# A change to a kernel

A Trainium2 kernel in raw Bass. Each change is traced through the code before it is run; then its result is given, and at the end why.

## The inputs

From the reference program:

~~~python
D_MODEL = 1024
BATCH = 1
SEQ = 1024
DEPTH = 1
DEC_BATCH = 1
DEC_SEQ = 64
PAST_LEN = 2048
CHUNK = 64
HEAD_DIM = 64
N_HEADS_A = 8
N_IDX_HEADS = 8
IDX_DIM = 64
TOPK_MAX = 256
N_HEADS_B = 8
N_KV_B = 2
GROUP_B = N_HEADS_B // N_KV_B
WINDOW = 128
WINDOW_CHUNKS = WINDOW // CHUNK
NUM_BUCKETS = 32
MAX_DISTANCE = 1024
D_FF = 4 * D_MODEL
EPS = 1e-6
Q_BLOCK = 128
NEG_INF = -1e30
WIDTH_A = N_HEADS_A * HEAD_DIM
WIDTH_B = N_HEADS_B * HEAD_DIM
SPLITS = (WIDTH_A, HEAD_DIM, HEAD_DIM, N_IDX_HEADS * IDX_DIM, IDX_DIM, N_IDX_HEADS,
          WIDTH_B, N_KV_B * HEAD_DIM, N_KV_B * HEAD_DIM, D_MODEL, D_MODEL)
IN_COLS = sum(SPLITS)
kernel_name = 'hybrid_stream_dsa_swa_step'
_drawn_inputs = setup_inputs
def setup_inputs(seed: int = 0) -> dict:
    key = jax.random.key(seed)
    ks = jax.random.split(key, 24)
    f32 = jnp.float32
    def nrm(k, shape, s):
        return jax.random.normal(k, shape, f32) * s
    w_c = min(WINDOW, PAST_LEN)
    return {
        'x_prompt': nrm(ks[0], (BATCH, SEQ, D_MODEL), 1.0),
        'x_sample': nrm(ks[1], (DEC_BATCH, DEC_SEQ, D_MODEL), 1.0),
        'cache_k_a': nrm(ks[2], (DEPTH, DEC_BATCH, PAST_LEN, HEAD_DIM), 1.0),
        'cache_v_a': nrm(ks[3], (DEPTH, DEC_BATCH, PAST_LEN, HEAD_DIM), 1.0),
        'cache_kidx': nrm(ks[4], (DEPTH, DEC_BATCH, PAST_LEN, IDX_DIM), 1.0),
        'cache_k_win': nrm(ks[5], (DEPTH, DEC_BATCH, w_c, N_KV_B, HEAD_DIM), 1.0),
        'cache_v_win': nrm(ks[6], (DEPTH, DEC_BATCH, w_c, N_KV_B, HEAD_DIM), 1.0),
        'c_prompt': nrm(ks[7], (BATCH, D_MODEL), 1.0),
        'c_sample': nrm(ks[8], (DEC_BATCH, D_MODEL), 1.0),
        'w_ada': nrm(ks[9], (DEPTH, D_MODEL, 6 * D_MODEL), 0.5 * D_MODEL ** -0.5),
        'b_ada': nrm(ks[10], (DEPTH, 6 * D_MODEL), 0.02),
        'g_norm1': 1.0 + nrm(ks[11], (DEPTH, D_MODEL), 0.05),
        'w_in': nrm(ks[12], (DEPTH, D_MODEL, IN_COLS), D_MODEL ** -0.5),
        'w_oa': nrm(ks[13], (DEPTH, WIDTH_A, D_MODEL), WIDTH_A ** -0.5),
        'w_ob': nrm(ks[14], (DEPTH, WIDTH_B, D_MODEL), WIDTH_B ** -0.5),
        'w_out': nrm(ks[15], (DEPTH, D_MODEL, D_MODEL), D_MODEL ** -0.5),
        'sinks': nrm(ks[16], (DEPTH, N_HEADS_B), 1.0),
        'rel_table': nrm(ks[17], (NUM_BUCKETS, N_HEADS_A + N_HEADS_B), 0.5),
        'g_norm2': 1.0 + nrm(ks[18], (DEPTH, D_MODEL), 0.05),
        'w_up': nrm(ks[19], (DEPTH, D_MODEL, D_FF), D_MODEL ** -0.5),
        'w_down': nrm(ks[20], (DEPTH, D_FF, D_MODEL), D_FF ** -0.5),
        'g_final': 1.0 + nrm(ks[21], (D_MODEL,), 0.05),
    }
def setup_inputs(seed=0):
    import zlib
    import numpy as np
    out = dict(_drawn_inputs(seed))
    spreads = {}
    factors = {'cache_k_a': 3.769,
     'cache_v_a': 3.176,
     'cache_kidx': 3.468,
     'sinks': 22.651,
     'rel_table': 4.677}
    for name, (base, spread) in spreads.items():
        noise = np.random.default_rng([zlib.crc32(name.encode()), seed]).standard_normal(out[name].shape)
        drawn = base * np.exp(spread * noise) if base else spread * noise
        out[name] = jnp.asarray(drawn.astype(out[name].dtype))
    for name, factor in factors.items():
        out[name] = (out[name] * factor).astype(out[name].dtype)
    return out
~~~

## The kernel

This version passes the check below. Parts that the changes do not touch are left out, as marked.

~~~python
from contextlib import ExitStack, contextmanager
import concourse.bass as bass
from concourse import mybir
F32 = mybir.dt.float32
F32R = mybir.dt.float32r
I32 = mybir.dt.int32
ALU = mybir.AluOpType
ACT = mybir.ActivationFunctionType
AX = mybir.AxisListType.X
P = 128
DM = 1024
SEQ = 1024
DEC = 64
PAST = 2048
CHUNK = 64
# ... lines 16 to 23 left out
IN_COLS = 4040
TOK = SEQ + DEC
KT = DM // P
NT = 9
# ... lines 28 to 30 left out
ACTW = KT * TOK
# ... lines 32 to 34 left out
T_QA, T_KV, T_QI, T_KI, T_QB, T_KB, T_VB, T_GATE, NTILE = 0, 4, 5, 9, 10, 14, 15, 16, 32
# ... lines 36 to 59 left out
class Count:
    def __init__(self, n=0):
        self.n = n
    def next(self, k=1):
        self.n = self.n + k
        return self.n
@contextmanager
def loop(eng, trips, per):
    start = {c: c.n for c in per}
    with eng.Fori(0, trips) as i:
        for c, k in per.items():
            c.n = start[c] + i * k
        yield i
    for c, k in per.items():
        c.n = start[c] + trips * k
def attention_units():
    units = []
    for br in "ab":
        for pair in range(4):
# ... lines 79 to 91 left out
    for n, u in enumerate(units + [None]):
        if u:
# ... lines 94 to 98 left out
            tiles = [(lane, kb) for lane in range(u["lanes"]) for kb in range(-(-u["w"] // P))]
            u["groups"] = []
            for k0 in range(0, len(tiles), 4):
                u["groups"].append((group, weighs[group % 2], tiles[k0:k0 + 4]))
# ... lines 103 to 111 left out
def hybrid_step(nc, x_prompt, x_sample, cache_k_a, cache_v_a, cache_kidx, cache_k_win, cache_v_win,
# ... lines 113 to 116 left out
    with ExitStack() as ctx:
        ARENA, ARENA_AT = 53200, 16512
        ctx.enter_context(nc.sbuf_tensor("arena", [P, ARENA], F32))
        def at(name, shape, dt, off):
            size = 1
            for s in shape[1:]:
                size *= s
            assert off + size <= ARENA, name
            return nc.alloc_sbuf_tensor_at(name, shape, dt, offset=ARENA_AT + 4 * off)
        A, B, C = 0, 2 * ACTW, 4 * ACTW
        W = 5 * ACTW
# ... lines 128 to 140 left out
        swap = keep("swap", [P, P])
# ... lines 142 to 151 left out
        w_tok = keep("w_tok", [P, NT, 8])
        row_sq = keep("row_sq", [P, NT])
        row_rstd = keep("row_rstd", [P, NT])
# ... lines 155 to 179 left out
        x_sq = at("x_sq", [P, DM], F32, B + 13312)
# ... lines 181 to 183 left out
        bias_rows = at("bias_rows", [16, RELS], F32, A)
        mod_rows = at("mod_rows", [2, 6 * DM], F32, C)
        x_tok = [at(f"x_tok{s}", [P, DM], F32, x_at) for s, x_at in
                 enumerate((C + 6144, C + 7168, B + 8192, B + 9216, z_out_at, z_out_at + 1024))]
        h_hi = at("h_hi", [P, KT, TOK], F32R, A)
        h_lo = at("h_lo", [P, KT, TOK], F32R, A + ACTW)
# ... lines 190 to 207 left out
        sign_dump = [at(f"sign_dump{s}", [P, SKEYS], F32, B + 12480 - s * SKEYS) for s in range(2)]
        kA_hi = at("kA_hi", [P, TOK], F32R, A)
        kA_lo = at("kA_lo", [P, TOK], F32R, A + 1088)
        kv_tok = at("kv_tok", [P, NT, P], F32, A + 2176)
        vb_tok = at("vb_tok", [P, NT, P], F32, A + 3328)
# ... lines 213 to 224 stand in the diff
        kAS_lo = at("kAS_lo", [P, PAST], F32R, B + ACTW + 2048)
        biasS = at("biasS", [P, SKEYS], F32, B + ACTW + 4096)
        tok_raw = at("tok_raw", [P, 4, TOK], F32, A + 8640)
        kA_raw = at("kA_raw", [P, TOK], F32, B)
        cacheA = at("cacheA", [P, 16, 2, HD], F32, B + 1088)
        kidx_tok = at("kidx_tok", [P, NT, P], F32, B + 3136)
        kb_tok = at("kb_tok", [P, NT, P], F32, B + 4288)
# ... lines 232 to 236 left out
        biasBS = at("biasBS", [P, 4, 3 * CHUNK], F32, A)
        vwin = at("vwin", [P, P], F32, A + 768)
        kwin_d = at("kwin_d", [P, 2, 2, HD], F32, A + 896)
        kB_raw = at("kB_raw", [P, 2, TOK], F32, A + 4480)
        m_hi = at("m_hi", [P, KT, TOK], F32R, A)
        m_lo = at("m_lo", [P, KT, TOK], F32R, A + ACTW)
        gate = [at(f"gate{s}", [P, 2, TOK], F32, C + 2 * TOK * s) for s in range(2)]
# ... lines 244 to 249 left out
        sq_sum = at("sq_sum", [P, TOK], F32, A)
        sq_tmp = at("sq_tmp", [P, 2, TOK], F32, A + 1088)
        rstd_b = at("rstd_b", [P, TOK], F32, A + 3264)
        h2_n = at("h2_n", [P, 2, TOK], F32, A + 4352)
        h2_f = at("h2_f", [P, 2, TOK], F32, A + 6528)
        ones = at("ones", [P, P], F32, A + 8704)
        u_hi = at("u_hi", [P, 4, TOK], F32R, A)
        u_lo = at("u_lo", [P, 4, TOK], F32R, A + 4352)
        u_relu = at("u_relu", [P, 2, 368], F32, A + 8832)
        u_sq = at("u_sq", [P, 2, 368], F32, A + 9568)
        g_fin = at("g_fin", [P, DM], F32, A + 11016)
        y_sq = at("y_sq", [P, DM], F32, A + 12040)
        y_out = [at(f"y_out{s}", [P, DM], F32, A + 13064 + 1024 * s) for s in range(2)]
        fin_sq = at("fin_sq", [P, NT], F32, A + 15112)
        fin_rstd = at("fin_rstd", [P, NT], F32, A + 15128)
        psum = ctx.enter_context(nc.psum_tensor("psum", [P, 8, 512], F32))
        psum_w = psum[:, :, :].rearrange("p b c -> p (b c)")
        def bank(b, n=512, rows=slice(0, P)):
            return psum_w[rows, 512 * b:512 * b + n]
        zT = nc.dram_tensor("zT_scratch", (NTILE * P, TOK), F32, kind="Internal")
        xTd = nc.dram_tensor("xT_scratch", (DM, TOK), F32, kind="Internal")
        relF = nc.dram_tensor("rel_bias_scratch", (16, RELS), F32, kind="Internal")
        names = {}
        def sem(name):
            if name not in names:
                names[name] = ctx.enter_context(nc.semaphore(name))
            return names[name]
        block = ctx.enter_context(nc.Block())
        units = attention_units()
        NU = len(units)
        starts = [u["n"] + 1 for u in units if u["blk"] is None]
        starts = [0] + starts
        NA = starts[4]
        def ahead(n):
            return units[n + 2] if n + 2 < (NA if n < NA else NU) else None
# ... lines 285 to 291 stand in the diff
        pieces += [(NSEL - 1, pr, SEL_SAMPLE, c0, min(1024, SKEYS - c0)) for pr in range(4) for c0 in range(0, SKEYS, 1024)]
        NPIECE = len(pieces)
        XRING = len(x_tok)
        AHEAD = 4
        def sel_cols(n):
            if n < NSEL - 1:
# ... lines 298 to 300 left out
        def _(sp):
            jobs = Count()
            raw_in = sem("raw_in0"), sem("raw_in1")
            def twice(dst, make_src, signal):
                for half in range(2):
                    sp.dma_start(dst(slice(64 * half, 64 * half + 64)), make_src(half)).then_inc(signal, 16)
            sp.dma_start(ident[:, :], ident_in).then_inc(sem("ident_in"), 16)
            sp.dma_start(swap[:, :], swap_in).then_inc(sem("swap_in"), 16)
            sp.dma_start(onehot[:, :], onehot_in).then_inc(sem("table_in"), 16)
            sp.dma_start(table_sb[:, :], rel_table).then_inc(sem("table_in"), 16)
            for src, r0, n in ((b_ada, 0, 48), (g_norm1, 48, 8), (g_norm2, 56, 8), (c_prompt, 64, 8), (c_sample, 72, 8)):
                sp.dma_start(vec_rows[r0:r0 + n, :], bass.AP(src.tensor, 0, [[P, n], [1, P]])).then_inc(sem("vec_in"), 16)
            sp.dma_start(sink_b[:, :], bass.AP(sinks.tensor, 0, [[0, P], [1, 8]])).then_inc(sem("sink_in"), 16)
            def load_ada(n, slot):
                sp.dma_start(ada_w[slot][:, :, :],
                             bass.AP(w_ada.tensor, n * 512, [[6 * DM, P], [P * 6 * DM, KT], [1, 512]]))\
                    .then_inc(sem(f"ada_in{slot}"), 16)
            def load_x(t):
                if t >= XRING:
                    sp.wait_ge(sem("xn_turned"), t - XRING + 1)
                src = x_prompt[0, t * P:t * P + P, :] if t < NBLK else x_sample[0, :, :]
                sp.dma_start(x_tok[t % XRING][0:(P if t < NBLK else DEC), :], src).then_inc(sem(f"x_in{t % XRING}"), 16)
            def store_xT(t):
                n = P if t < NBLK else DEC
                sp.wait_ge(sem("xT_staged"), t + 1)
                sp.dma_start(bass.AP(xTd, t * P, [[TOK, P], [P * TOK, KT], [1, n]]),
                             xT_out[t % 2][:, :, 0:n]).then_inc(sem(f"xT_stored{t % 2}"), 16)
            for n in range(4):
                load_x(n)
                if n >= 2:
                    sp.wait_ge(sem("ada_used"), n - 1)
# ... lines 332 to 343 stand in the diff
                    sp.dma_start(dst, src).then_inc(raw_in[slot], 16)
            def tiles(slot, k=KT):
# ... lines 346 to 360 stand in the diff
            sp.wait_ge(sem("xT_stored0"), 16 * 5)
            sp.wait_ge(sem("xT_stored1"), 16 * 4)
            twice(lambda r: kI_raw[r, :], lambda half: bass.AP(zT, T_KI * P * TOK, [[TOK, HD], [1, TOK]]), sem("kI_in"))
            for half in range(2):
                sp.dma_start(cacheI[:, :, half, :], cache_kidx[0, 0].rearrange("(t p) d -> p t d", p=P))\
                    .then_inc(sem("cacheI_in"), 16)
            sp.dma_start(wI_rows[:, :], bass.AP(zT, WIDX_ROW * TOK, [[TOK, 8], [1, SEQ]])).then_inc(sem("wI_in"), 16)
            sp.dma_start(wIS_rows[:, :].rearrange("p (h q) -> p h q", h=2),
                         bass.AP(zT, WIDX_ROW * TOK + SEQ, [[2 * TOK, 4], [TOK, 2], [1, DEC]]))\
                .then_inc(sem("wI_in"), 16)
            for n, b in enumerate(SEL_BLOCKS + [NBLK]):
# ... lines 372 to 374 left out
                twice(lambda r: qI_raw[r, :, 0:w],
                      lambda half: bass.AP(zT, T_QI * P * TOK + b * P, [[TOK, HD], [HD * TOK, 8], [1, w]]), sem("qI_in"))
            project(0, 1)
            project(10, 3)
            project(16, 8)
# ... lines 380 to 382 left out
            for m, t in enumerate((T_KV, T_KI, T_KB, T_VB)):
                sp.dma_start(tok_raw[:, m, :], bass.AP(zT, t * P * TOK, [[TOK, P], [1, TOK]])).then_inc(sem(f"tok_in{m}"), 16)
            twice(lambda r: kA_raw[r, :], lambda half: bass.AP(zT, T_KV * P * TOK, [[TOK, HD], [1, TOK]]), sem("kA_in"))
            for half in range(2):
                sp.dma_start(cacheA[:, :, half, :], cache_k_a[0, 0].rearrange("(t p) d -> p t d", p=P))\
                    .then_inc(sem("cacheA_in"), 16)
            sp.dma_start(cacheV[:, :, :], cache_v_a[0, 0].rearrange("(t p) d -> p t d", p=P)).then_inc(sem("cacheV_in"), 16)
            sp.dma_start(biasB[:, :, :], bass.AP(relF, 8 * RELS + REL0 - P - (P - 1), [[1, P], [RELS, 8], [1, 2 * P]]))\
                .then_inc(sem("biasB_in"), 16)
            def load_q(hh):
                if hh:
                    sp.wait_ge(sem("q_split"), hh)
                row = T_QA * P + hh * HD if hh < 8 else T_QB * P + (hh - 8) * HD
                twice(lambda r: q_raw[r, :], lambda half: bass.AP(zT, row * TOK, [[TOK, HD], [1, TOK]]), sem("q_in"))
            def load_bias(pair):
                for half in range(2):
                    hh = 2 * pair + half
                    if pair:
                        sp.wait_ge(sem("biased"), starts[pair - 1] + (8, 12)[half])
                    sp.dma_start(biasA[half][:, :], bass.AP(relF, hh * RELS + REL0 - (SEQ - P) - (P - 1), [[1, P], [1, SEQ]]))\
                        .then_inc(sem(f"biasA_in{half}"), 16)
                if pair:
                    sp.wait_ge(sem("biased"), starts[pair])
                twice(lambda r: biasS[r, :],
                      lambda half: bass.AP(relF, (2 * pair + half) * RELS + REL0 - PAST - (DEC - 1), [[1, DEC], [1, SKEYS]]),
# ... lines 408 to 428 left out
            sp.wait_ge(sem("y_done"), NA)
            for half in range(2):
                r = slice(64 * half, 64 * half + 64)
                sp.dma_start(kwin_d[:, :, half, :], cache_k_win[0, 0]).then_inc(sem("kwin_in"), 16)
                sp.dma_start(kB_raw[r, :, :], bass.AP(zT, T_KB * P * TOK, [[TOK, HD], [HD * TOK, 2], [1, TOK]]))\
                    .then_inc(sem("kB_in"), 16)
                sp.dma_start(biasBS[r, :, :], bass.AP(relF, (8 + half) * RELS + REL0 - P - (DEC - 1),
                                                      [[1, DEC], [2 * RELS, 4], [1, 3 * CHUNK]])).then_inc(sem("biasBS_in"), 16)
# ... lines 437 to 455 stand in the diff
                for u in range(2):
                    load_w(u, [(tiles(u), cols(w_out, DM, i * (2 * P) + P * u))])
            with loop(sp, 8, {jobs: 8}) as c:
                for d in range(4):
                    load_w(d % 2, [(tiles(d % 2), cols(w_up, DFF, c * 512 + P * d))])
                for d in range(4):
                    load_w(d % 2, [(tiles(d % 2, 4), cols(w_down, DM, c * (512 * DM) + 256 * d, 4))])
            sp.wait_ge(sem("h2_done"), KT)
            sp.dma_start(g_fin[:, :], bass.AP(g_final.tensor, 0, [[0, P], [1, DM]])).then_inc(sem("gfin_in"), 16)
            for t in range(NT):
# ... lines 466 to 472 left out
        def _(pl):
            jobs = Count()
            raw_in = [Count(), Count()]
            hi_made = Count()
            pl.sem_inc(sem("w_split"), 2)
            def split(slot, dmas=1):
                j = jobs.next()
                pl.wait_ge(sem(f"raw_in{slot}"), raw_in[slot].next(16 * dmas))
                pl.wait_ge(sem("w_used"), j)
                pl.sem_inc(sem("split_begun"), 1)
                pl.tensor_copy(w_hi[slot][:, :], w_raw[slot][:, :]).then_inc(sem("w_hi_made"), 1)
                pl.wait_ge(sem("w_hi_made"), hi_made.next())
                pl.tensor_tensor(w_lo[slot][:, :], w_raw[slot][:, :], w_hi[slot][:, :].bitcast(F32),
                                 ALU.subtract).then_inc(sem("w_split"), 1)
            def splits(trips, body, dmas=1):
                per = {jobs: body, hi_made: body, raw_in[0]: 8 * body * dmas, raw_in[1]: 8 * body * dmas}
# ... lines 489 to 500 stand in the diff
                pl.wait_ge(sem("qI_hi"), n + 1)
                pl.tensor_tensor(v, qI_raw[64:P, :, 0:w], v.bitcast(F32), ALU.subtract).then_inc(sem("qI_split"), 1)
                pl.wait_ge(sem("qI_split"), n + 1)
            splits(1, 2)
# ... lines 505 to 511 stand in the diff
                pl.wait_ge(sem("q_split"), hh + 1)
                if hh % 2 == 1:
                    pair = hh // 2
# ... lines 515 to 522 stand in the diff
            splits(8, 8)
        @block.tensor
        def _(pe):
            uses = Count()
            jobs = Count()
            def group_product(slot, kt, wk, wc, a_hi, a_lo, ak, c0, n, b, first=False):
# ... lines 529 to 531 left out
                for m, (k, a) in enumerate(zip(wk, ak)):
                    for p, (w, x) in enumerate(((whi, a_hi), (whi, a_lo), (wlo, a_hi))):
# ... lines 534 to 539 left out
            def start_job():
                pe.wait_ge(sem("w_split"), 2 + jobs.next())
            per = {jobs: 2, uses: 6}
            def project(trips, after=None):
                with loop(pe, trips, dict(per)) as i:
                    for u in range(2):
                        start_job()
                        for g, (c0, n) in enumerate(GROUPS):
                            group_product(u, KT, range(KT), slice(0, P), h_hi, h_lo, range(KT), c0, n, 3 * u + g, first=(g == 0))
                        if after:
                            after(i, u)
# ... lines 551 to 562 left out
            def ada(n, in_count, slot):
# ... lines 564 to 568 left out
                ins.then_inc(sem("ada_used"), 1)
            pe.wait_ge(sem("rel_copied"), 1)
            def turn_x(t):
                n = P if t < NBLK else DEC
                pe.wait_ge(sem(f"x_in{t % XRING}"), 16 * (t // XRING + 1))
                if t >= 1:
                    pe.wait_ge(sem("xT_staged"), t)
                for k in range(KT):
                    ins = pe.transpose(bank(0, 1024)[:, k * P:k * P + n], x_tok[t % XRING][0:n, k * P:k * P + P],
# ... lines 578 to 589 left out
            for t in range(NT):
# ... lines 591 to 594 left out
                for k in range(KT):
                    ins = pe.transpose(bank(2 + 2 * (t % 2), 1024)[:, k * P:k * P + n],
                                       x_tok[t % XRING][0:n, k * P:k * P + P], ident[0:n, 0:n])
                ins.then_inc(sem("xn_turned"), 1)
                if t + AHEAD < NT:
                    turn_x(t + AHEAD)
            pe.wait_ge(sem("h_lo_done"), NT)
            pe.wait_ge(sem("xT_staged"), NT)
            pe.wait_ge(sem("mod_done"), 1)
            project(4, after=lambda i, u: ada(i * 2 + (4 + u), i * 16 + 48, u))
# ... lines 605 to 623 left out
            for n, (grp, h, _, c0, w) in enumerate(pieces):
# ... lines 625 to 641 left out
            project(1)
            project(3)
            project(8)
            pe.wait_ge(sem("bank_free"), uses.n + NBANK)
            for m in range(4):
# ... lines 647 to 650 left out
                for t in range(NT):
                    n = P if t < NBLK else DEC
                    ins = pe.transpose(bank(b0, 1152, slice(0, n))[:, t * P:t * P + P], tok_raw[:, m, t * P:t * P + n], ident[:, :])
                ins.then_inc(sem("tok_turned"), 1)
            pe.wait_ge(sem("cacheA_in"), 32)
            turn_cache(cacheA, "cacheA_turned", "kAS_lo_done")
            for name, v in (("tok_done", 4), ("kA_lo_done", 1), ("kAS_lo_done", 2), ("mask_ready", 1), ("cacheV_in", 16)):
                pe.wait_ge(sem(name), v)
            def logits(u):
# ... lines 660 to 671 stand in the diff
                        pe.wait_ge(sem("piece_biased"), piece - 1)
                    base = 2 * (piece % 2)
                    parts = []
                    if u["br"] == "a" and u["blk"] is not None:
                        parts = [(cc, min(512, w - cc), kA_hi[:, cc:cc + min(512, w - cc)], kA_lo[:, cc:cc + min(512, w - cc)])
                                 for cc in range(0, w, 512)]
                    elif u["br"] == "a":
# ... lines 679 to 682 left out
                    elif u["blk"] is not None:
                        k0 = max(0, u["blk"] - 1) * P
# ... lines 685 to 688 left out
                    for lane, q in enumerate(queries):
                        for cc, n, khi, klo in parts:
                            out0 = 512 * (base + lane)
                            out = psum_w[:, out0 + cc:out0 + cc + n]
                            masked = u["br"] == "a" and (u["blk"] is None or u["blk"] >= 2)
                            diag = u["br"] == "a" and not masked and cc + n == w
                            pe.matmul(out, q, khi, start=True, stop=False)
                            ins = pe.matmul(out, q, klo, start=False, stop=not (masked or diag))
                            if masked:
                                m0 = (SEL_SAMPLE if u["blk"] is None else SEL_OFF[u["blk"]]) + c0 + cc
# ... lines 699 to 703 left out
            def values(u, kb):
                own = u["w"] - P * kb < P
                if u["br"] == "a":
                    tok = kv_tok[:, kb if u["blk"] is not None else NBLK, HD:P]
                    return tok[0:DEC] if own else (tok if u["blk"] is not None else cacheV[:, kb, :])
                g = u["pair"] // 2
                c = slice(g * HD, g * HD + HD)
                if u["blk"] is not None:
                    return vb_tok[:, max(0, u["blk"] - 1) + kb, c]
                return vb_tok[0:DEC, NBLK, c] if own else vwin[:, c]
            def turn_probs(u, g, tiles):
# ... lines 715 to 717 left out
                for m, (lane, kb) in enumerate(tiles):
# ... lines 719 to 721 left out
            def weigh(u, g, before, tiles):
# ... lines 723 to 725 left out
                for m, (lane, kb) in enumerate(tiles):
# ... lines 727 to 729 left out
                ins.then_inc(sem(f"probT_used{s}"), 1)
            def turn_outputs(pair):
                pe.wait_ge(sem("y_done"), starts[pair + 1])
                for g, tl in units[starts[pair + 1] - 1]["turn"]:
                    s, k = g % 2, g // 2
# ... lines 735 to 741 stand in the diff
            logits(units[1])
            for u in units:
                n = u["n"]
                pe.wait_ge(sem("probs_made"), n + 1)
                groups = u["groups"]
                for g, _, tiles in groups[:2]:
                    turn_probs(u, g, tiles)
# ... lines 749 to 752 left out
                for k, (g, before, tiles) in enumerate(groups):
                    weigh(u, g, before, tiles)
                    if k + 2 < len(groups):
                        turn_probs(u, groups[k + 2][0], groups[k + 2][2])
                if turned_pair(n) is not None:
                    turn_outputs(turned_pair(n))
                if n + 1 == NA:
                    pe.wait_ge(sem("kwin_in"), 32)
                    pe.wait_ge(sem("piece_biased"), through(NA))
# ... lines 762 to 766 left out
                    logits(units[n + 1])
                    logits(units[n + 2])
            turn_outputs(7)
            for g, _ in units[NU - 1]["turn"]:
                pe.wait_ge(sem(f"turn_read{g % 2}"), g // 2 + 1)
            per_mix = {jobs: 2, uses: 12}
            with loop(pe, 4, per_mix):
                for u in range(2):
                    start_job()
                    for g, (c0, n) in enumerate(GROUPS):
                        for br in range(2):
                            group_product(u, KT, range(4 * br, 4 * br + 4), slice(0, P), y_hi[br], y_lo[br], range(4),
                                          c0, n, 2 * g + br, first=(g == 0 and br == 0))
            pe.wait_ge(sem("mixed"), 6 + 24)
            with loop(pe, 4, dict(per)):
                for u in range(2):
                    start_job()
                    for g, (c0, n) in enumerate(GROUPS):
# ... lines 785 to 787 left out
            for g, (c0, n) in enumerate(GROUPS):
# ... lines 789 to 791 left out
            u_made = Count()
            with loop(pe, 8, {jobs: 8, uses: 36, u_made: 12}):
                for d in range(4):
                    start_job()
                    for g, (c0, n) in enumerate(GROUPS):
# ... lines 797 to 799 left out
                for d in range(4):
                    start_job()
                    for q in range(2):
                        for g, (c0, n) in enumerate(GROUPS):
# ... lines 804 to 806 left out
            for t in range(NT):
# ... lines 808 to 814 left out
        def _(ac):
# ... lines 816 to 827 left out
            ac.activation(swap_r[:, :], swap[:, :], ACT.Copy).then_inc(sem("swap_r_done"), 1)
# ... lines 829 to 832 left out
            def ada_out(n, slot):
                ac.wait_ge(sem("ada_used"), n + 1)
                ac.activation(mod_rows[:, bass.ds(n * 512, 512)] if not isinstance(n, int) else mod_rows[:, n * 512:n * 512 + 512],
                              bank(6 + slot, 512, slice(0, 2)), ACT.Copy).then_inc(sem("ada_out"), 1)
            def x_stats(t):
                n = P if t < NBLK else DEC
                ac.wait_ge(sem(f"x_in{t % XRING}"), 16 * (t // XRING + 1))
# ... lines 840 to 846 left out
                ac.activation(xT_out[t % 2][:, :, 0:n], bank(0, 1024).rearrange("p (k c) -> p k c", k=KT)[:, :, 0:n],
                              ACT.Copy).then_inc(sem("xT_staged"), 1)
# ... lines 849 to 852 left out
            for t in range(NT):
                n = P if t < NBLK else DEC
                ac.wait_ge(sem("h_f_done"), t + 1)
                ac.activation(h_hi[:, :, t * P:t * P + n], h_f[t % 2][:, :, 0:n], ACT.Copy).then_inc(sem("h_hi_done"), 1)
                if t + AHEAD < NT:
                    x_stats(t + AHEAD)
            passes = Count()
            def z_evacuate(t0, trips, with_ada=False, select=False):
                with loop(ac, trips, {zs: 2, uses: 6, passes: 4 * select}) as i:
                    for u in range(2):
                        ac.wait_ge(sem(f"z_stored{u}"), zs.n * 8 + 16)
                        for g, (c0, n) in enumerate(GROUPS):
                            ac.wait_ge(sem("acc_full"), uses.next() + 1)
                            ac.activation(z_out[:, u, c0:c0 + n], bank(3 * u + g, n), ACT.Copy).then_inc(sem("bank_free"), 1)
# ... lines 867 to 869 left out
                        ac.dma_start(bass.AP(zT, i * (2 * P * TOK) + (t0 + u) * P * TOK, [[TOK, P], [1, TOK]]),
                                     z_out[:, u, :]).then_inc(sem(f"z_stored{u}"), 16)
                        if with_ada:
# ... lines 873 to 880 left out
            z_evacuate(2, 4, with_ada=True)
            def keys_hi(dst, src, read, value, signal):
                ac.wait_ge(sem(read), value)
                ac.activation(dst, src, ACT.Copy, scale=HD ** -0.5).then_inc(sem(signal), 1)
# ... lines 885 to 887 left out
            def q_stack(n):
                w = P if n < NSEL - 1 else DEC
                ac.wait_ge(sem("qI_in"), 32 * (n + 1))
                if n >= 2:
                    last = max(k for k, p in enumerate(pieces) if p[0] == n - 2)
                    ac.wait_ge(sem("dots_made"), last + 1)
                ac.activation(qI_hl[n % 2][:, 0:8 * w].rearrange("p (h q) -> p h q", h=8), qI_raw[:, :, 0:w], ACT.Copy)\
                    .then_inc(sem("qI_hi"), 1)
            q_stack(0)
            for n, (grp, h, _, c0, w) in enumerate(pieces):
# ... lines 898 to 904 left out
            ac.activation(half_sum[0:DEC, :], score[DEC:P, SEL_SAMPLE:SEL_W], ACT.Copy).then_inc(sem("half_copied"), 1)
# ... lines 906 to 910 left out
            ac.activation(selmask[DEC:P, SEL_SAMPLE:SEL_W], selmask[0:DEC, SEL_SAMPLE:SEL_W].bitcast(F32), ACT.Copy)\
                .then_inc(sem("mask_ready"), 1)
            keys_hi(kA_hi[:, :], kA_raw[:, :], "kA_in", 32, "kA_hi_done")
            for m in range(2):
                keys_hi(kAS_hi[:, 1024 * m:1024 * m + 1024], bank(6, 1024), "cacheA_turned", m + 1, "kAS_hi_done")
            ac.wait_ge(sem("tok_done"), 4)
            def q_hi(hh):
                ac.wait_ge(sem("q_in"), 32 * (hh + 1))
# ... lines 919 to 925 stand in the diff
                for lane in range(u["lanes"]):
                    x = buffer(u)[:, 512 * lane:512 * lane + u["w"]]
                    ins = ac.activation(x, x, ACT.Exp, bias=nmax[:, s, lane:lane + 1], accum_out=rsum[:, s, lane:lane + 1])
                if u["br"] == "b":
                    ins.then_inc(sem("exp_b"), 1)
                    ins = ac.activation(esink[:, s, 0:u["lanes"]], esink[:, s, 0:u["lanes"]], ACT.Exp)
                ins.then_inc(sem("probs_made"), 1)
            def copy_turned(g, before, n):
                if g % 2 == 0:
                    return
                ac.wait_ge(sem("turned1"), g // 2 + 1)
                if before:
                    ac.wait_ge(sem("probT_used1"), before)
                ac.activation(probT[1][:, 0:n], bank(5, n), ACT.Copy).then_inc(sem("turn_read1"), 1)
            def turn_hi(pair):
                br, m = divmod(pair, 4)
                if pair == 0:
                    ac.wait_ge(sem("out_stored"), 16 * 12)
                for g, tl in units[starts[pair + 1] - 1]["turn"]:
                    c0, n = tl[0] * P, min(4 * P, TOK - tl[0] * P)
                    ac.wait_ge(sem(f"turned{g % 2}"), g // 2 + 1)
                    ac.activation(y_hi[br][:, m, c0:c0 + n], bank(4 + g % 2, n), ACT.Copy).then_inc(sem("turn_hi"), 1)
            q_hi(0)
            q_hi(1)
            ac.wait_ge(sem("sink_ready"), 1)
            probs(units[0])
            probs(units[1])
            for u in units:
                n = u["n"]
                for g, before, tiles in u["groups"][:2]:
                    copy_turned(g, before, P * len(tiles))
                if ahead(n):
                    probs(ahead(n))
                for g, before, tiles in u["groups"][2:]:
                    copy_turned(g, before, P * len(tiles))
                for pair in range(7):
                    for half in range(2):
                        if n == starts[pair] + 3 + 3 * half:
                            q_hi(2 * pair + 2 + half)
                if turned_pair(n) is not None:
                    turn_hi(turned_pair(n))
                if n + 1 == NA:
                    ac.wait_ge(sem("kB_in"), 32)
                    keys_hi(kB_hi[:, :, :], kB_raw[:, :, :], "piece_made", through(NA), "kB_hi_done")
                    keys_hi(kBS_hi[:, :, :].rearrange("p g k -> p (g k)"), bank(0, 2 * P), "kwin_turned", 1, "kB_hi_done")
                    probs(units[n + 1])
                    probs(units[n + 2])
            turn_hi(7)
            mixes, gates = Count(), Count()
            with loop(ac, 4, {mixes: 6, gates: 32}) as i:
                for u in range(2):
                    ac.wait_ge(sem(f"gate_in{u}"), gates.n + 32)
                    ac.activation(gate[u][:, :, :], gate[u][:, :, :], ACT.Sigmoid).then_inc(sem("gates_ready"), 1)
                    for g, (c0, n) in enumerate(GROUPS):
                        ac.wait_ge(sem("mix_summed"), mixes.next())
                        ac.activation(m_hi[:, bass.ds(i * 2 + u, 1), c0:c0 + n], mixS[(3 * u + g) % 2][:, 0:n].unsqueeze(1), ACT.Copy)\
# ... lines 982 to 989 left out
            for k in range(KT):
# ... lines 991 to 998 left out
                ac.activation(h2_hi[:, k, :], h2_f[:, k % 2, :], ACT.Copy).then_inc(sem("h2_hi_done"), 1)
            us = Count()
            with loop(ac, 8, {us: 12}):
                for d in range(4):
                    for g, (c0, n) in enumerate(GROUPS):
# ... lines 1004 to 1007 left out
                        ac.activation(u_hi[:, d, c0:c0 + n], u_sq[:, s, 0:n], ACT.Copy).then_inc(sem("u_hi_done"), 1)
# ... lines 1009 to 1016 left out
        def _(dv):
# ... lines 1018 to 1179 left out
            link(dv.memset(biasB[64:P, :, 3 * CHUNK:4 * CHUNK], NEG))
            link(dv.memset(biasB[0:64, :, 0:CHUNK], NEG))
            def biased(u):
                s, n = u["n"] % 3, u["n"]
                if n >= 3:
                    g = units[n - 3]["groups"][-1][0]
                    dv.wait_ge(sem(f"turned{g % 2}"), g // 2 + 1)
                if u["blk"] is None and n >= starts[1]:
                    m = [p["n"] for p in units if p["blk"] is None and p["n"] < n][-1]
                    for g, _, _ in units[m]["groups"][-2:]:
                        dv.wait_ge(sem(f"turned{g % 2}"), g // 2 + 1)
                if u["br"] == "a" and u["blk"] is not None:
                    c = slice(SEQ - P - P * u["blk"], SEQ)
                    for h in u["heads"]:
                        dv.wait_ge(sem(f"biasA_in{h % 2}"), 16 * (u["pair"] + 1))
                    biases = [biasA[h % 2][:, c] for h in u["heads"]]
                elif u["br"] == "a":
                    dv.wait_ge(sem("biasS_in"), 32 * (u["pair"] + 1))
                    biases = [biasS[:, :]]
                elif u["blk"] is not None:
                    biases = [biasB[:, h, (P if u["blk"] == 0 else 0):2 * P] for h in u["heads"]]
# ... lines 1201 to 1203 left out
                for m, (piece, c0, w) in enumerate(u["pieces"]):
                    dv.wait_ge(sem("piece_made"), piece + 1)
                    for lane, bias in enumerate(biases):
# ... lines 1207 to 1217 left out
                if u["br"] == "a":
                    ins = dv.tensor_scalar(nmax[:, s, lanes], top, -1.0, None, ALU.mult)
                else:
                    h, pr = u["heads"][0], u["pair"]
                    sink, nsink = ((sink_b[:, h:h + 2], nsink_b[:, h:h + 2]) if u["blk"] is not None
# ... lines 1223 to 1226 left out
            def copy_turned(g, before, n):
                if g % 2:
                    return
                dv.wait_ge(sem("turned0"), g // 2 + 1)
# ... lines 1231 to 1233 left out
            def turn_lo(pair):
                br, m = divmod(pair, 4)
                for k, (g, tl) in enumerate(units[starts[pair + 1] - 1]["turn"]):
                    c0, n = tl[0] * P, min(4 * P, TOK - tl[0] * P)
                    dv.wait_ge(sem("turn_hi"), 3 * pair + k + 1)
                    dv.tensor_tensor(y_lo[br][:, m, c0:c0 + n], bank(4 + g % 2, n), y_hi[br][:, m, c0:c0 + n].bitcast(F32),
                                     ALU.subtract).then_inc(sem(f"turn_read{g % 2}"), 1)
# ... lines 1241 to 1247 stand in the diff
                    link(dv.tensor_tensor(den[:, s, L], rsum[:, s, L], esink[:, s, L], ALU.add))
                    total = den[:, s, L]
                link(dv.reciprocal(rden[:, s, L], total))
                g, before, _ = u["groups"][-1]
                dv.wait_ge(sem(f"probT_used{g % 2}"), before + 1)
                if u["blk"] is None:
                    for half in range(2):
                        r = slice(64 * half, 64 * half + 64)
                        ins = dv.tensor_scalar(y[0:DEC, NBLK, HD * half:HD * half + HD], bank(6 + n % 2, HD, r),
                                               rden[r, s, 0:1], None, ALU.mult)
                elif u["lanes"] == 2:
                    ins = dv.tensor_tensor(y[:, u["blk"], :].rearrange("p (l d) -> p l d", l=2),
                                           bank(6 + n % 2, P).rearrange("p (l d) -> p l d", l=2),
                                           rden[:, s, :].unsqueeze(2).broadcast_to([P, 2, HD]), ALU.mult)
                else:
                    c = HD * (u["heads"][0] % 2)
                    ins = dv.tensor_scalar(y[:, u["blk"], c:c + HD], bank(6 + n % 2, HD), rden[:, s, 0:1], None, ALU.mult)
                ins.then_inc(sem("y_done"), 1)
            biased(units[0])
            biased(units[1])
            for u in units:
                n = u["n"]
                for g, before, tiles in u["groups"][:2]:
                    copy_turned(g, before, P * len(tiles))
                if ahead(n):
                    biased(ahead(n))
                for g, before, tiles in u["groups"][2:]:
                    copy_turned(g, before, P * len(tiles))
                normalised(u)
                if turned_pair(n) is not None:
                    turn_lo(turned_pair(n))
                if n + 1 == NA:
# ... lines 1280 to 1282 left out
                    biased(units[n + 1])
                    biased(units[n + 2])
            turn_lo(7)
            dv.sem_inc(sem("mixed"), 6)
            uses.n = 3 * 32
            mixes, gates = Count(), Count()
            with loop(dv, 4, {uses: 12, mixes: 6, gates: 2}) as i:
                for u in range(2):
                    dv.wait_ge(sem("gates_ready"), gates.next())
                    for g, (c0, n) in enumerate(GROUPS):
                        s = (3 * u + g) % 2
                        dv.wait_ge(sem("acc_full"), uses.next() + 1)
                        dv.tensor_tensor(mixA[s][:, 0:n], bank(2 * g, n), gate[u][:, 0, c0:c0 + n], ALU.mult)\
                            .then_inc(sem("bank_free"), 1)
                        dv.wait_ge(sem("acc_full"), uses.next() + 1)
                        dv.tensor_tensor(mixB[s][:, 0:n], bank(2 * g + 1, n), gate[u][:, 1, c0:c0 + n], ALU.mult)\
# ... lines 1299 to 1303 left out
                        dv.tensor_tensor(m_lo[:, bass.ds(i * 2 + u, 1), c0:c0 + n], mixS[s][:, 0:n].unsqueeze(1),
                                         m_hi[:, bass.ds(i * 2 + u, 1), c0:c0 + n].bitcast(F32), ALU.subtract)\
                            .then_inc(sem("mixed"), 1)
            dv.wait_ge(sem("xT_in"), 16)
            def add_scaled(m, part, g, b):
                c0, n = GROUPS[g]
                spans = [(c0, n, 0)] if c0 + n <= SEQ else [(c0, SEQ - c0, 0), (SEQ, c0 + n - SEQ, 1)]
                for a, w, s in spans:
                    if isinstance(m, int):
                        x, gt = xT[:, m, a:a + w], modT[:, 8 * part + m, s:s + 1]
                    else:
                        x = xT[:, bass.ds(m, 1), a:a + w]
                        gt = modT[:, bass.ds(m + 8 * part, 1), s]
# ... lines 1317 to 1404 left out
~~~

## The check

Each version is built for the chip and then run in the instruction-level simulator with its race detector on. The run must end, and the outputs must be finite and agree with the reference within bounds. A version can fail by a data race, a semaphore race, a deadlock, NaN or inf, wrong values, a read of memory that it has not written, or a refusal by the build. The simulator fills memory that was never written with NaN and refuses most reads of bytes that still belong to an earlier tile.

## Change 1, to the kernel above

~~~diff
--- before.py
+++ after.py
@@ -213,12 +213,14 @@
         cacheV = at("cacheV", [P, 16, HD], F32, A + 4480)
         biasA = [at(f"biasA{s}", [P, SEQ], F32, A + 5504 + 1024 * s) for s in range(2)]
         q_raw = at("q_raw", [P, TOK], F32, A + 7552)
-        q_hl = [at(f"q_hl{s}", [P, TOK], F32R, (A + 8640, A + 9728, W + 3264, W + 4352)[s]) for s in range(4)]
-        q_pair = [at(f"q_pair{s}", [P, P], F32R, (A + 10816, W + 5440)[s]) for s in range(2)]
+        q_hl = [at(f"q_hl{s}", [P, TOK], F32R, (A + 8640, A + 9728, W + 3264, W + 4352, A + 4480, A + 5568)[s])
+                for s in range(6)]
+        q_pair = [at(f"q_pair{s}", [P, P], F32R, (A + 10816, W + 5440, A + 6656)[s]) for s in range(3)]
         logit = [at(f"logit{s}", [P, 1024], F32, A + 10944 + 1024 * s) for s in range(3)]
         logit_s = at("logit_s", [P, SKEYS], F32, W)
+        logit_w = at("logit_w", [P, 3 * CHUNK], F32, A + 6784)
         probT = [at(f"probT{s}", [P, 4 * P], F32, A + 15168 + 512 * s) for s in range(2)]
-        y_tok = [at(f"y_tok{s}", [P, NT, P], F32, (A + 16192, W + 2112)[s]) for s in range(2)]
+        y_tok = [at(f"y_tok{s}", [P, NT, P], F32, (A + 16192, W + 2112, A + 1152)[s]) for s in range(3)]
         y_hi = [at(f"y{b}_hi", [P, 4, TOK], F32R, B + ACTW * n) for n, b in enumerate("AB")]
         y_lo = [at(f"y{b}_lo", [P, 4, TOK], F32R, B + ACTW * n + 4352) for n, b in enumerate("AB")]
         kAS_hi = at("kAS_hi", [P, PAST], F32R, B + ACTW)
@@ -285,7 +287,15 @@
         def turned_pair(n):
             return starts.index(n - 1) - 1 if n - 1 in starts[1:] else None
         def buffer(u):
-            return logit_s if u["blk"] is None else logit[u["n"] % 3]
+            if u["blk"] is None:
+                return logit_s if u["br"] == "a" else logit_w
+            return logit[u["n"] % 3]
+        mix_free = [max(g // 2 + 1 for g, _, _ in units[NU - 1]["groups"] + units[NU - 2]["groups"] + units[NU - 3]["groups"]
+                        if g % 2 == s) for s in range(2)]
+        def pair_slot(pair):
+            return 0 if pair % 2 == 0 else (1 if pair < 4 else 2)
+        def q_slot(hh):
+            return 2 * pair_slot(hh // 2) + hh % 2
         def through(n):
             return units[n - 1]["pieces"][-1][0] + 1
         pieces = [(n, h, SEL_OFF[b], 0, P * (b + 1)) for n, b in enumerate(SEL_BLOCKS) for h in range(8)]
@@ -332,12 +342,6 @@
                 load_ada(n, n % 2)
                 if n >= 2:
                     store_xT(n - 2)
-            for t in range(4, XRING):
-                load_x(t)
-            for t in range(2, NT):
-                store_xT(t)
-                if XRING <= t + 4 < NT:
-                    load_x(t + 4)
             def load_w(slot, srcs):
                 sp.wait_ge(sem("w_split"), jobs.next())
                 for dst, src in srcs:
@@ -346,15 +350,29 @@
                 return w_raw[slot][:, :].rearrange("p (k n) -> p k n", k=k)
             def cols(w, width, col, k=KT):
                 return bass.AP(w.tensor, col, [[width, P], [P * width, k], [1, 1024 // k]])
+            def load_in(t0, u, i=0):
+                col = (t0 + u) * P - (56 if t0 >= T_QB else 0)
+                load_w(u, [(tiles(u), cols(w_in, IN_COLS, i * (2 * P) + col))])
             def project(t0, trips, with_ada=False):
                 with loop(sp, trips, {jobs: 2}) as i:
                     for u in range(2):
-                        col = (t0 + u) * P - (56 if t0 >= T_QB else 0)
-                        load_w(u, [(tiles(u), cols(w_in, IN_COLS, i * (2 * P) + col))])
+                        load_in(t0, u, i)
                         if with_ada:
-                            sp.wait_ge(sem("ada_used"), i * 2 + (3 + u))
-                            load_ada(i * 2 + (4 + u), u)
-            project(2, 4, with_ada=True)
+                            sp.wait_ge(sem("ada_used"), i * 2 + (5 + u))
+                            load_ada(i * 2 + (6 + u), u)
+            load_in(2, 0)
+            for t in range(4, XRING):
+                load_x(t)
+            for t in range(2, NT):
+                store_xT(t)
+                if XRING <= t + 4 < NT:
+                    load_x(t + 4)
+            for u in range(2):
+                if u:
+                    load_in(2, u)
+                sp.wait_ge(sem("ada_used"), 3 + u)
+                load_ada(4 + u, u)
+            project(4, 3, with_ada=True)
             for slot in range(2):
                 sp.wait_ge(sem(f"z_stored{slot}"), 16 * 5)
             sp.wait_ge(sem("mod_done"), 2)
@@ -437,19 +455,29 @@
             sp.dma_start(vwin[:, :], wide(cache_v_win)).then_inc(sem("vwin_in"), 16)
             for hh in range(10, 16):
                 load_q(hh)
-            for g, _ in units[NU - 1]["turn"]:
+            def load_mix_w(i, u):
+                load_w(u, [(tiles(u)[:, 4 * m:4 * m + 4, :],
+                            bass.AP(w.tensor, i * (2 * P) + P * u, [[DM, P], [P * DM, 4], [1, P]]))
+                           for m, w in enumerate((w_oa, w_ob))])
+            def load_gates(i, u):
+                for g in range(2):
+                    sp.dma_start(gate[u][:, g, :],
+                                 bass.AP(zT, i * (2 * P * TOK) + (T_GATE + KT * g + u) * P * TOK, [[TOK, P], [1, TOK]]))\
+                        .then_inc(sem(f"gate_in{u}"), 16)
+            for g, _ in units[NA - 1]["turn"]:
                 sp.wait_ge(sem(f"turned{g % 2}"), g // 2 + 1)
-            mixed = Count(3)
-            with loop(sp, 4, {jobs: 2, mixed: 6}) as i:
+            load_mix_w(0, 0)
+            load_mix_w(0, 1)
+            sp.wait_ge(sem("turned0"), mix_free[0])
+            sp.wait_ge(sem("turned1"), mix_free[1])
+            load_gates(0, 0)
+            load_gates(0, 1)
+            mixed = Count(6)
+            with loop(sp, 3, {jobs: 2, mixed: 6}) as i:
                 for u in range(2):
-                    load_w(u, [(tiles(u)[:, 4 * m:4 * m + 4, :],
-                                bass.AP(w.tensor, i * (2 * P) + P * u, [[DM, P], [P * DM, 4], [1, P]]))
-                               for m, w in enumerate((w_oa, w_ob))])
-                    sp.wait_ge(sem("mixed"), mixed.n + 3 * u)
-                    for g in range(2):
-                        sp.dma_start(gate[u][:, g, :],
-                                     bass.AP(zT, i * (2 * P * TOK) + (T_GATE + KT * g + u) * P * TOK, [[TOK, P], [1, TOK]]))\
-                            .then_inc(sem(f"gate_in{u}"), 16)
+                    load_mix_w(i + 1, u)
+                    sp.wait_ge(sem("mixed"), mixed.n + (3 * u + 3))
+                    load_gates(i + 1, u)
             sp.wait_ge(sem("mixed"), 6 + 24)
             sp.dma_start(xT[:, :, :], bass.AP(xTd, 0, [[TOK, P], [P * TOK, KT], [1, TOK]])).then_inc(sem("xT_in"), 16)
             with loop(sp, 4, {jobs: 2}) as i:
@@ -489,12 +517,14 @@
                 with loop(pl, trips, per):
                     for u in range(body):
                         split(u % 2, dmas)
+            split(0)
             for t in range(NT):
                 n = P if t < NBLK else DEC
                 pl.wait_ge(sem("h_hi_done"), t + 1)
                 pl.tensor_tensor(h_lo[:, :, t * P:t * P + n], h_f[t % 2][:, :, 0:n],
                                  h_hi[:, :, t * P:t * P + n].bitcast(F32), ALU.subtract).then_inc(sem("h_lo_done"), 1)
-            splits(4, 2)
+            split(1)
+            splits(3, 2)
             for n in range(NSEL):
                 w = P if n < NSEL - 1 else DEC
                 v = qI_hl[n % 2][64:P, 0:8 * w].rearrange("p (h q) -> p h q", h=8)
@@ -505,7 +535,7 @@
             splits(3, 2)
             splits(8, 2)
             for hh in range(16):
-                q = q_hl[hh % 4]
+                q = q_hl[q_slot(hh)]
                 pl.wait_ge(sem("q_hi"), hh + 1)
                 pl.tensor_tensor(q[64:P, :], q_raw[64:P, ::-1], q[64:P, :].bitcast(F32), ALU.subtract)\
                     .then_inc(sem("q_split"), 1)
@@ -515,8 +545,8 @@
                     if pair >= 2:
                         pl.wait_ge(sem("piece_made"), through(starts[pair - 1]))
                     for half in range(2):
-                        pl.tensor_copy(q_pair[pair % 2][:, 64 * half:64 * half + 64],
-                                       q_hl[(hh - 1 + half) % 4][:, 0:DEC].bitcast(F32)).then_inc(sem("q_pair_done"), 1)
+                        pl.tensor_copy(q_pair[pair_slot(pair)][:, 64 * half:64 * half + 64],
+                                       q_hl[q_slot(hh - 1 + half)][:, 0:DEC].bitcast(F32)).then_inc(sem("q_pair_done"), 1)
                     pl.wait_ge(sem("q_pair_done"), hh + 1)
             splits(4, 2, dmas=2)
             splits(4, 2)
@@ -660,12 +690,12 @@
                 pair = u["pair"] + 4 * (u["br"] == "b")
                 if u["blk"] is None:
                     pe.wait_ge(sem("q_pair_done"), 2 * (pair + 1))
-                    queries = [q_pair[pair % 2][:, :]]
+                    queries = [q_pair[pair_slot(pair)][:, :]]
                 else:
                     q0 = TOK - P - P * u["blk"]
                     hh = [8 * (u["br"] == "b") + h for h in u["heads"]]
                     pe.wait_ge(sem("q_split"), hh[-1] + 1)
-                    queries = [q_hl[h % 4][:, q0:q0 + P] for h in hh]
+                    queries = [q_hl[q_slot(h)][:, q0:q0 + P] for h in hh]
                 g = u["pair"] // 2
                 for piece, c0, w in u["pieces"]:
                     if piece >= 2:
@@ -735,7 +765,7 @@
                     pe.wait_ge(sem(f"turn_read{s}"), k)
                     for m, t in enumerate(tl):
                         n = P if t < NBLK else DEC
-                        ins = pe.matmul(bank(4 + s)[:, m * P:m * P + n], y_tok[pair % 2][0:n, t, :], swap[0:n, P - n:P],
+                        ins = pe.matmul(bank(4 + s)[:, m * P:m * P + n], y_tok[pair_slot(pair)][0:n, t, :], swap[0:n, P - n:P],
                                         start=True, stop=True)
                     ins.then_inc(sem(f"turned{s}"), 1)
             logits(units[0])
@@ -919,7 +949,7 @@
                 if hh >= 4:
                     ac.wait_ge(sem("q_pair_done"), 2 * (hh // 2 - 1))
                     ac.wait_ge(sem("piece_made"), through(starts[hh // 2 - 1]))
-                ac.activation(q_hl[hh % 4][:, :], q_raw[:, ::-1], ACT.Copy).then_inc(sem("q_hi"), 1)
+                ac.activation(q_hl[q_slot(hh)][:, :], q_raw[:, ::-1], ACT.Copy).then_inc(sem("q_hi"), 1)
             def probs(u):
                 s = u["n"] % 3
                 ac.wait_ge(sem("biased"), u["n"] + 1)
@@ -1241,7 +1271,7 @@
             def normalised(u):
                 n, s, L = u["n"], u["n"] % 3, slice(0, u["lanes"])
                 pair = u["pair"] + 4 * (u["br"] == "b")
-                y = y_tok[pair % 2]
+                y = y_tok[pair_slot(pair)]
                 dv.wait_ge(sem("probs_made"), n + 1)
                 total = rsum[:, s, L]
                 if u["br"] == "b":
~~~

### Trace

1. The hunks, in order.
 - Buffers: `q_hl` gains slots at A+4480 and A+5568, `q_pair` gains A+6656, `logit_w` is new at A+6784 (192 columns), `y_tok` gains A+1152.
 - Helpers: `buffer`, `mix_free`, `pair_slot` and `q_slot` are new or changed.
 - SP start: weight tile 2 loads before the late x tiles; `project(2, 4)` becomes two hand-written loads plus `project(4, 3)`; the ada offsets move by 2.
 - SP end: mix weights wait for the turn groups of unit NA-1, the first gates for `mix_free`, and the loop has 3 trips with `mixed` starting at 6.
 - Pool: `split(0)` before the h_lo loop, `split(1)` after it, then `splits(3, 2)`; slot renames.
 - PE, ACT, DVE: slot renames only.

2. Addresses. ACTW = 8·1088 = 8704, B = 17408, C = 34816, W = 43520. In A: cacheV 4480–5504, biasA 5504–7552, q_raw from 7552. New: q_hl4 4480–5568, q_hl5 5568–6656, q_pair2 6656–6784, logit_w 6784–6976. They are mutually disjoint and stop below q_raw. `kB_raw` covers 4480–6656, so q_hl4 and q_hl5 lie on it. y_tok2 covers 1152–2304, over kA_lo and the first 128 columns of kv_tok; biasBS, vwin and kwin_d end at 1152, and vb_tok starts at 3328.

3. Slots. `pair_slot` for pairs 0..7 gives 0,1,0,1,0,2,0,2. Slot 2 is thus used by pairs 5 and 7, heads 10, 11, 14, 15, as q_hl4 and q_hl5. Reuse is always by pair-2, the distance that `through(starts[hh // 2 - 1])` and `through(starts[pair - 1])` cover. Writers (ACT, Pool, DVE) and readers (Pool, PE) all use the same function, so no name is stale.

4. Does q_hi(10) overwrite kB_raw while it is read? ACT reads kB_raw itself in `keys_hi(kB_hi...)` at n+1 == NA. q_hi(10) comes at n = starts[4]+3. By then ACT has run `probs` for units beyond NA, each waiting on `biased`, which needs `piece_made` from branch-b logits. The lower half of those keys has to be made from kB_raw before such logits; the line that makes it (1280 to 1282) is left out, but a product with klo cannot come earlier. cacheV's last reader is unit NA-1's weigh, and kB_raw itself is loaded only after `y_done` NA. Ordered.

5. q_pair2 and logit_w lie on biasA1. Its last reader is DVE in pair 3. Pool writes q_pair2 after `q_hi` 11 or 12, which follows ACT's waits on `biased` above NA. DVE writes logit_w for the first branch-b sample unit, after its own waits on `probs_made` for the units that read biasA1, which follow ACT's waits on `biased`. Logits there span 192 columns, one lane, so `buffer(u)[:, 0:192]` fits. For the next sample unit the earlier one's `turned` is awaited by the existing `biased` lines, and the first waits on unit NA-1's groups. Ends inside bounds.

6. y_tok2: first write is `normalised` of pair 5, after y_done of NA. kA_lo's last reads are branch-a logits, kv_tok's are branch-a weighs; both precede y_done NA. Pair 7 rewrites it after DVE ran `turn_lo(5)`, which follows `turned` through `turn_hi`. Whether kB_hi sits at 1152 is in omitted lines 232 to 236, so nothing is concluded from it.

7. Can weights land in W during branch b? The old tenants are logit_s, y_tok1, q_hl2, q_hl3, q_pair1. Pair 3 is their last user. The wait is on `units[NA - 1]["turn"]`, the groups that PE issues in `turn_outputs(3)` at n = NA+1, after `y_done` 52 or whatever NA is. The Trainium skill says matmuls start and complete in program order, so earlier transposes of logit_s and logits from q_hl2/3 are finished. DVE's y_tok1 writes are covered by y_done. Pool's split writes follow raw_in, hence the same wait. W is free.

8. Gates at C..C+4352. They wait for the largest `turned` counts over units NU-1, NU-2, NU-3. Branch-b units have at most 4 tiles, one group each (two lanes of 256 columns, or one of 192), so three successive groups hold both parities and neither `max` is empty. Once the last unit's transposes are done, all logits and all bias additions are done; the weighs that remain read their values (vb_tok, vwin) and probT in A. Nothing printed in C is then live.

9. `mixed`: DVE adds 6, then 3 per u, 6 per trip. New loop trip 0: u=0 waits 6+0+3 = 9, the first gate slot consumed; u=1 waits 12. Trip 1: 15, 18. Trip 2, loading gates of trip 3: 6+12+3 = 21 and 24. Each equals completion of the preceding use of that slot. Gate loads total 4 per slot, 32 each, matching `gates.n + 32`. Mix jobs: 2+3·2 = 8, as before; the first two loads do not wait on anything that needs gates, so no cycle.

10. m_hi writes in A: could they now beat branch b's readers? ACT writes after `mix_summed`, which needs PE products issued after `turn_outputs(7)` and its `turn_read` waits. PE waited there for y_done of pair 7, so vb_tok and vwin are finished; y_tok2's last reads, the matmuls of `turn_outputs(7)`, are covered by those `turn_read` waits.

11. SP start. jobs: load_in(2,0) = 1, load_in(2,1) = 2, then 3 trips of 2, total 8, columns for tiles 2,3,4..9 as before. Ada: 4 and 5 wait for 3 and 4; trip 0 loads 6, 7 on 5, 6; trip 2 loads 10, 11 on 9, 10. Each waits n-1 and has slot parity n%2. Correct.

12. Does Pool's early `split(0)` stall? It needs raw_in0 ≥ 16 (load issued after store_xT(1), with `w_split` initially 2) and `w_used` ≥ 1. The credit for `w_used` is in omitted lines. If it came only from a matmul of the first job, the former kernel would also hang, since that job waits for w_split 3. The printed run from `turn_x` to `project(4...)` on PE holds no such increment after the h_lo wait. So the credit precedes it, or comes from another engine. `split(1)` may need job 1's progress, and it stands after the h_lo loop, where PE can start job 1 from split(0). No visible cycle.

13. hi_made and raw_in counts: two hand splits give 2, 16 and 16; the loops start from there with 2 and 16 per trip. Early contents of W other than the weights, if any, are in omitted lines; the early buffers printed with an address lie in A, B, C or at z_out_at.

14. Forecast: no fault followed to failure. The riskiest new access is the gate load into C under running weighs, closed by `sp.wait_ge(sem("turned1"), mix_free[1])` with its partner; next is q_hl4 on kB_raw, closed by ACT's `biased` waits. The expectation is a pass, with doubt from unprinted placements of kB_hi and the `w_used` credit.

Verdict before the run: it passes the check (chance of passing: 77 in 100).

### Result

The version passed the check.

## Why change 1 passed

A near version deadlocked:

~~~text
DeadlockException: Deadlock detected!
simulate(): machine quiescent with 35 timeline(s) still parked — deadlock:
  core 0 I-1263: parked on SemWait { wait: SyncWait { sync_type: semaphore, id: 113, ant_name: Some("xT_staged"), wait_mode: sem_ge_imm, wait_value: Some(7), wait_reg: None }, receive_overhead_ns: 29 }
  core 0 I-254: parked on SemWait { wait: SyncWait { sync_type: semaphore, id: 113, ant_name: Some("xT_staged"), wait_mode: sem_ge_imm, wait_value: Some(7), wait_reg: None }, receive_overhead_ns: 0 }
[cut]
~~~

From that version to this one:

~~~diff
--- before.py
+++ after.py
@@ -343,10 +343,4 @@
                 if n >= 2:
                     store_xT(n - 2)
-            for t in range(4, XRING):
-                load_x(t)
-            for t in range(2, NT):
-                store_xT(t)
-                if XRING <= t + 4 < NT:
-                    load_x(t + 4)
             def load_w(slot, srcs):
                 sp.wait_ge(sem("w_split"), jobs.next())
@@ -357,13 +351,27 @@
             def cols(w, width, col, k=KT):
                 return bass.AP(w.tensor, col, [[width, P], [P * width, k], [1, 1024 // k]])
+            def load_in(t0, u, i=0):
+                col = (t0 + u) * P - (56 if t0 >= T_QB else 0)
+                load_w(u, [(tiles(u), cols(w_in, IN_COLS, i * (2 * P) + col))])
             def project(t0, trips, with_ada=False):
                 with loop(sp, trips, {jobs: 2}) as i:
                     for u in range(2):
-                        col = (t0 + u) * P - (56 if t0 >= T_QB else 0)
-                        load_w(u, [(tiles(u), cols(w_in, IN_COLS, i * (2 * P) + col))])
+                        load_in(t0, u, i)
                         if with_ada:
-                            sp.wait_ge(sem("ada_used"), i * 2 + (3 + u))
-                            load_ada(i * 2 + (4 + u), u)
-            project(2, 4, with_ada=True)
+                            sp.wait_ge(sem("ada_used"), i * 2 + (5 + u))
+                            load_ada(i * 2 + (6 + u), u)
+            load_in(2, 0)
+            for t in range(4, XRING):
+                load_x(t)
+            for t in range(2, NT):
+                store_xT(t)
+                if XRING <= t + 4 < NT:
+                    load_x(t + 4)
+            for u in range(2):
+                if u:
+                    load_in(2, u)
+                sp.wait_ge(sem("ada_used"), 3 + u)
+                load_ada(4 + u, u)
+            project(4, 3, with_ada=True)
             for slot in range(2):
                 sp.wait_ge(sem(f"z_stored{slot}"), 16 * 5)
~~~

The easiest place to break is Pool's new `split(0)` ahead of the `h_lo` loop. It waits for `raw_in0`, which only SP's load of weight tile 2 raises, and until it passes Pool makes no `h_lo_done`. `load_in(2, 0)` keeps this right: it stands before `for t in range(2, NT): store_xT(t)`. It follows only stores 0 and 1, and its `w_split` wait of 1 is met by `pl.sem_inc(sem("w_split"), 2)`.

The near version issued that load after the store loop. `h_f` has two slots, so `h_f` for t = 2 likely waits on `h_lo_done` (that wait is left out). ACT then sits at `h_f_done` 3 before `x_stats(6)`, and `xT_staged` stays at 6, from tiles 0 to 5. `store_xT(6)` needs 7, as the message says. The other parked wait for 7 is likely PE's `turn_x(7)`. SP could not reach its load, so Pool could not move: a cycle. The rule comes from the code: in-order streams on SP and Pool, each waiting for a later item of the other. The gate and weight prefetches hold through the `turned` and `mixed` waits.

On a chip. No chip run of this version is shown, and a pass in the simulator leaves that open.

The trace in hindsight. The forecast was right. Step 12 decided it: "load issued after store_xT(1)" is the order that breaks the cycle. It did not follow the stores of tiles 2 to 8 back to Pool's `h_lo` loop, and step 14 ranked the gate load as riskiest instead.

One count is loose. Step 5: "after `q_hi` 11 or 12"; the wait is `hh + 1`, which is 12 for head 11.

The counts in steps 9 and 11 recompute. Steps 4, 7 and 12 rested partly on left-out lines: the line that makes the lower half of the `kB_raw` keys, the place of `w_raw`, the `w_used` credit; NA as 52 is a guess. The pass settles those doubts for the simulator.

To carry over. When work on one in-order queue is hoisted ahead of a loop, find the load that feeds it on the other queue and check that nothing issued before that load waits, through slot reuse, on the loop now behind it.
